# A change to a kernel

A Trainium2 kernel in raw Bass for eight cores. Each change is traced through the code before it is run; then its result is given, and at the end why.

## The inputs

From the reference program:

~~~python
D_MODEL = 1024
BATCH = 4
SEQ = 4096
DEPTH = 2
DEC_BATCH = 128
DEC_SEQ = 4
PAST_LEN = 16384
ATT_HEADS = 8
ATT_KV_HEADS = 2
HEAD_DIM = 64
GROUP = ATT_HEADS // ATT_KV_HEADS
ATT_WIDTH = ATT_HEADS * HEAD_DIM
KV_WIDTH = ATT_KV_HEADS * HEAD_DIM
WINDOW = 128
Q_BLOCK = 128
ROT_DIM = HEAD_DIM // 4
ROPE_THETA = 500000.0
HG_HEADS = 4
HG_DK = 128
HG_DV = 128
HG_KEY_WIDTH = HG_HEADS * HG_DK
HG_VAL_WIDTH = HG_HEADS * HG_DV
HG_CHUNK = 32
MIX_WIDTH = ATT_WIDTH + HG_VAL_WIDTH
IN_WIDTH = ATT_WIDTH + 2 * KV_WIDTH + 2 * HG_KEY_WIDTH + 2 * HG_VAL_WIDTH
D_FF = 4 * D_MODEL
EPS = 1e-6
def setup_inputs(seed: int = 0) -> dict:
    key = jax.random.key(seed)
    ks = jax.random.split(key, 16)
    f32 = jnp.float32
    nrm = lambda k, shape: jax.random.normal(k, shape, dtype=f32)
    return {
        'x_prompt': nrm(ks[0], (BATCH, SEQ, D_MODEL)),
        'x_sample': nrm(ks[1], (DEC_BATCH, DEC_SEQ, D_MODEL)),
        'cache_k': nrm(ks[2], (DEPTH, DEC_BATCH, WINDOW, ATT_KV_HEADS, HEAD_DIM)),
        'cache_v': nrm(ks[3], (DEPTH, DEC_BATCH, WINDOW, ATT_KV_HEADS, HEAD_DIM)),
        'state_hgrn': 0.3 * nrm(ks[4], (DEPTH, DEC_BATCH, HG_HEADS, HG_DK, HG_DV)),
        'attn_norm': 1.0 + 0.02 * nrm(ks[5], (DEPTH, D_MODEL)),
        'w_in': nrm(ks[6], (DEPTH, D_MODEL, IN_WIDTH)) * D_MODEL ** -0.5,
        'att_sinks': 0.5 * nrm(ks[7], (DEPTH, ATT_HEADS)),
        'hgrn_lower_bounds': 0.1 * nrm(ks[8], (DEPTH, HG_KEY_WIDTH)),
        'hgrn_out_norm': 1.0 + 0.02 * nrm(ks[9], (DEPTH, HG_DV)),
        'w_o': nrm(ks[10], (DEPTH, MIX_WIDTH, D_MODEL)) * MIX_WIDTH ** -0.5,
        'mlp_norm': 1.0 + 0.02 * nrm(ks[11], (DEPTH, D_MODEL)),
        'w_up': nrm(ks[12], (DEPTH, D_MODEL, D_FF)) * D_MODEL ** -0.5,
        'w_down': nrm(ks[13], (DEPTH, D_FF, D_MODEL)) * D_FF ** -0.5,
        'final_norm': 1.0 + 0.02 * nrm(ks[14], (D_MODEL,)),
    }
~~~

## The kernel

This version passes the check below. Parts that the changes do not touch are left out, as marked.

~~~python
import numpy as np
from contextlib import ExitStack
import concourse.bass as bass
import concourse.mybir as mybir
from concourse.bass_utils import run_bass_kernel_spmd
F32 = mybir.dt.float32
BF16 = mybir.dt.bfloat16
AF = mybir.ActivationFunctionType
ALU = mybir.AluOpType
AX = mybir.AxisListType
D = 1024
SEQ = 4096
NA = 21
NM = 11
CH = 2
NCH = 3
GS = CH * NCH
NSMP = 16
PAST = 16384
EPS = 1e-6
INW = 2816
DFF = 4096
NPASS = 8
class Prog:
    ENGS = ('pe', 'act', 'dve', 'pool', 'sp')
    def __init__(self, nc, es):
        self.nc = nc
        self.es = es
        self.eng = {'pe': nc.tensor, 'act': nc.scalar, 'dve': nc.vector, 'pool': nc.gpsimd, 'sp': nc.sync}
        self.cnt = {e: 0 for e in self.ENGS}
        self.semh = {k: es.enter_context(nc.semaphore('s_' + k)) for k in self.ENGS}
        self.dma_cnt = {}
        self.last_write = {}
        self.reads_since = {}
        self.seen = {e: {} for e in self.ENGS}
        self.nins = 0
    def _wait(self, e, tok):
        key, val = tok
        if self.seen[e].get(key, 0) >= val:
            return
        self.seen[e][key] = val
        self.eng[e].wait_ge(self.semh[key], val)
    def op(self, e, fn, reads=(), writes=(), dma=None):
        deps = []
        for r in reads:
            if r in self.last_write:
                deps.append(self.last_write[r])
        for w in writes:
            rs = self.reads_since.get(w, ())
            if rs:
                deps.extend(rs)
            elif w in self.last_write:
                deps.append(self.last_write[w])
        mx = {}
        for key, val in deps:
            if key == 'pe' and e == 'pe' and dma is None:
                continue
            if val > mx.get(key, 0):
                mx[key] = val
        for key, val in mx.items():
            self._wait(e, (key, val))
        self.nins += 1
        if dma is None:
            self.cnt[e] += 1
            tok = (e, self.cnt[e])
            fn(self.eng[e]).then_inc(self.semh[e], 1)
        else:
            k = 'dma:' + dma
            if k not in self.semh:
                self.semh[k] = self.es.enter_context(self.nc.semaphore('d%d' % len(self.semh)))
            self.dma_cnt[k] = self.dma_cnt.get(k, 0) + 16
            tok = (k, self.dma_cnt[k])
            fn(self.eng[e]).then_inc(self.semh[k], 16)
        for r in reads:
            self.reads_since.setdefault(r, []).append(tok)
        for w in writes:
            self.last_write[w] = tok
            self.reads_since[w] = []
        return tok
    def wait_for(self, e, keys):
        for r in keys:
            if r in self.last_write:
                self._wait(e, self.last_write[r])
    def barrier(self, skip=()):
        toks = [(k, v) for k, v in self.dma_cnt.items() if not any(k.startswith('dma:' + s) for s in skip)] + \
               [(k, self.cnt[k]) for k in self.ENGS if self.cnt[k]]
        for e in self.ENGS:
            for t in toks:
                self._wait(e, t)
    def emit(self):
        self.barrier()
def bc(ap, axis, shape):
    return ap.unsqueeze(axis).broadcast_to(shape)
def build_program():
    nc = bass.Bass("TRN2", target_bir_lowering=False)
    def din(name, shape, dt=F32):
        return nc.dram_tensor(name, list(shape), dt, kind="ExternalInput").ap()
    def dout(name, shape):
        return nc.dram_tensor(name, list(shape), F32, kind="ExternalOutput").ap()
    def dscr(name, shape):
        return nc.dram_tensor(name, list(shape), F32, kind="Internal").ap()
# ... lines 102 to 108 left out
    fin_g = din("fin_g", [1, D])
    w_in = [din("w_in%d" % i, [D, INW]) for i in range(3)]
    sinks = din("sinks", [3, 8])
    lbraw = din("lbraw", [2, 512])
    onorm = din("onorm", [3, 128])
    w_o = [din("w_o%d" % i, [D, D]) for i in range(3)]
    w_up = [din("w_up%d" % i, [D, DFF]) for i in range(3)]
    w_dn = [din("w_dn%d" % i, [DFF, D]) for i in range(3)]
    c_role = din("c_role", [128, 2])
    c_identf = din("c_identf", [128, 128])
# ... lines 119 to 129 left out
    c_mc0 = din("c_mc0", [128, 128])
    c_mns = din("c_mns", [128, 128])
    y_m = dout("y_m", [NM * 128, D])
    y_c = dout("y_c", [NM * 128, D])
    y_smp = dout("y_smp", [64, D])
    nk_p = dout("nk_p", [2, 128, 128])
    nv_p = dout("nv_p", [2, 128, 128])
    ns_p = dout("ns_p", [2, 4, 128, 128])
    nk_s = dout("nk_s", [2, NSMP, 128, 128])
    nv_s = dout("nv_s", [2, NSMP, 128, 128])
    ns_s = dout("ns_s", [2, NSMP, 4, 128, 128])
    x1 = dscr("x1", [(NA + 1) * 128, D])
    x2 = dscr("x2", [NM * 128, D])
    wub = [nc.dram_tensor("wub%d" % i, [NPASS, 128, 8, 512], BF16, kind="Internal").ap() for i in range(3)]
    wdb = [nc.dram_tensor("wdb%d" % i, [NPASS, 128, 4, D], BF16, kind="Internal").ap() for i in range(3)]
    xp = dscr("xp", [(NA + 2 * NM + 2) * 128, D])
    with ExitStack() as es:
        def sb(name, shape, dt=F32):
            return es.enter_context(nc.sbuf_tensor(name, list(shape), dt))
        def ps(name, shape, dt=F32):
            return es.enter_context(nc.psum_tensor(name, list(shape), dt))
        w_in_sb = sb("w_in_sb", [128, 8, INW], BF16)
        w_o_sb = sb("w_o_sb", [128, 8, D], BF16)
        ring = [(sb("wu%d" % i, [128, 8, 512], BF16), sb("wd%d" % i, [128, 4, D], BF16)) for i in range(2)]
        hTm = sb("hTm", [128, 8, GS * 128], BF16)
        xacc = sb("xacc", [128, GS, D])
        X = [sb("X%d" % i, [128, D]) for i in range(4)]
        uT = [sb("uT%d" % i, [128, 4, 256], BF16) for i in range(2)]
        rl = [sb("rl%d" % i, [128, 256], BF16) for i in range(2)]
        fing = sb("fing", [128, D])
        identf = sb("identf", [128, 128]); identb = sb("identb", [128, 128], BF16)
# ... lines 161 to 171 left out
        EPS_AP = sb("eps_ap", [128, 1])
# ... lines 173 to 180 left out
        FT = [ft[:, i * 512:(i + 1) * 512] for i in range(6)]
        FK = ['ft%d' % i for i in range(6)]
# ... lines 183 to 200 left out
        KC = sb("KC", [128, 1280], BF16)
# ... lines 202 to 204 left out
        S = [sb("S%d" % l, [128, 4, 128]) for l in range(2)]
# ... lines 206 to 208 left out
        KCT = ['mixa', 'mixh']
        vcs = [sb("vcs%d" % i, [128, 4, 2, 65], BF16) for i in range(2)]
        FB = [ps("FB0", [128, 512]), ps("FB1", [128, 512])]
        BB = [ps("BB0", [128, 512]), ps("BB1", [128, 512]), ps("BB2", [128, 512])]
        MB = [ps("MB0", [128, 512]), ps("MB1", [128, 512]), ps("MB2", [128, 512])]
        BK = ['BB0', 'BB1', 'BB2']
        P = Prog(nc, es)
        cnt = {}
        def nxt(k, n=2):
            v = cnt.get(k, 0) % n
            cnt[k] = cnt.get(k, 0) + 1
            return v
        def bfv(bank):
            return bank[:].bitcast(BF16)
        def fb():
            i = nxt('fb')
            return FB[i], 'FB%d' % i
        WGRP = [(0, 512), (512, 768), (768, 1280), (1280, 1792), (1792, 2304), (2304, 2816)]
        def load_w_in(l, order=range(6)):
            for gi in order:
                c0, c1 = WGRP[gi]
                P.op('pool', lambda e: e.dma_start(out=w_in_sb[:, :, c0:c1], in_=w_in[l][:, c0:c1].rearrange("(k p) n -> p k n", p=128)), writes=['w_in_g%d' % gi], dma='lw_in%d' % gi)
        def load_w_o(l):
            for hf in range(2):
                P.op('pool', lambda e: e.dma_start(out=w_o_sb[:, hf * 4:hf * 4 + 4, :], in_=w_o[l][hf * 512:(hf + 1) * 512, :].rearrange("(k p) n -> p k n", p=128)), writes=['w_o%d' % hf], dma='lw_o%d' % hf)
        stored_w = set()
        def load_wu(l, p_, slot):
            wu = ring[slot][0]
            if (l, p_) in stored_w:
                for hf in range(2):
                    P.op('sp', lambda e: e.dma_start(out=wu[:, hf * 4:hf * 4 + 4, :], in_=wub[l][p_][:, hf * 4:hf * 4 + 4, :]),
                         reads=['wub%d_%d' % (l, p_)], writes=['wu%d_%d' % (slot, hf)], dma='lsu%d_%d' % (slot, hf))
                return
            for hf in range(2):
                P.op('pool', lambda e: e.dma_start(out=wu[:, hf * 4:hf * 4 + 4, :], in_=w_up[l][hf * 512:(hf + 1) * 512, p_ * 512:(p_ + 1) * 512].rearrange("(k p) n -> p k n", p=128)),
                     writes=['wu%d_%d' % (slot, hf)], dma='lru%d_%d' % (slot, hf))
        def load_wd(l, p_, slot):
            wd = ring[slot][1]
            if (l, p_) in stored_w:
                for hf in range(2):
                    P.op('sp', lambda e: e.dma_start(out=wd[:, hf * 2:hf * 2 + 2, :], in_=wdb[l][p_][:, hf * 2:hf * 2 + 2, :]),
                         reads=['wdb%d_%d' % (l, p_)], writes=['wd%d_%d' % (slot, hf)], dma='lsd%d_%d' % (slot, hf))
                return
            for hf in range(2):
                P.op('pool', lambda e: e.dma_start(out=wd[:, hf * 2:hf * 2 + 2, :], in_=w_dn[l][p_ * 512 + hf * 256: p_ * 512 + (hf + 1) * 256, :].rearrange("(k p) n -> p k n", p=128)),
                     writes=['wd%d_%d' % (slot, hf)], dma='lrd%d_%d' % (slot, hf))
        def store_w(l, p_, slot):
            wu, wd = ring[slot]
            P.op('sp', lambda e: e.dma_start(out=wub[l][p_], in_=wu[:]), reads=['wu%d_0' % slot, 'wu%d_1' % slot], writes=['wub%d_%d' % (l, p_)], dma='su%d' % slot)
            P.op('sp', lambda e: e.dma_start(out=wdb[l][p_], in_=wd[:]), reads=['wd%d_0' % slot, 'wd%d_1' % slot], writes=['wdb%d_%d' % (l, p_)], dma='sd%d' % slot)
            stored_w.add((l, p_))
        cast_q = [(l, p_, w) for l in (1, 2) for p_ in range(NPASS) for w in range(2)]
        def cast_next():
            if not cast_q:
                return
            l, p_, w = cast_q.pop(0)
            if w == 0:
                P.op('pool', lambda e: e.dma_start(out=wub[l][p_], in_=w_up[l][:, p_ * 512:(p_ + 1) * 512].rearrange("(k p) n -> p k n", p=128)), writes=['wub%d_%d' % (l, p_)], dma='cu%d' % (p_ % 2))
            else:
                P.op('pool', lambda e: e.dma_start(out=wdb[l][p_], in_=w_dn[l][p_ * 512:(p_ + 1) * 512, :].rearrange("(k p) n -> p k n", p=128)), writes=['wdb%d_%d' % (l, p_)], dma='cd%d' % (p_ % 2))
                stored_w.add((l, p_))
        P.op('sp', lambda e: e.dma_start(out=X[0][:], in_=x_a[0:128, :]), writes=['X0'], dma='lX0')
        P.op('pool', lambda e: e.dma_start(out=identb[:], in_=c_identb), writes=['identb'], dma='cb0')
        P.op('pool', lambda e: e.memset(dmy, 0.0), writes=['dmy'])
        P.op('pool', lambda e: e.memset(EPS_AP[:], EPS), writes=['eps_ap'])
        P.op('pool', lambda e: e.dma_start(out=negm[:], in_=c_negm), writes=['negm'], dma='cb1')
        P.op('pool', lambda e: e.dma_start(out=ma[:], in_=c_ma.rearrange("a p n -> p a n")), writes=['ma'], dma='cb9')
        for i in range(3):
            P.op('pool', lambda e: e.memset(vaug[i][:], 1.0), writes=['vaug%d' % i])
        for i in range(2):
            P.op('pool', lambda e: e.memset(vcs[i][:], 1.0), writes=['vcs%d' % i])
        for l in range(2):
            P.op('pool', lambda e: e.memset(S[l][:], 0.0), writes=['S%d' % l])
        load_w_in(0, (0, 1))
        gstage = ft[0:48, 1024:1152]
# ... lines 284 to 286 left out
        for i, (t, d) in enumerate(cl_list):
            P.op('sp', lambda e: e.dma_start(out=t[:], in_=d), writes=[t.name], dma='c%d' % i)
        def load_cs(c0, n):
            P.op('sp', lambda e: e.dma_start(out=cosp[:, 0:n, :], in_=c_cosp[:, c0:c0 + n, :]), writes=['cosp'], dma='l_cos')
            P.op('sp', lambda e: e.dma_start(out=sinp[:, 0:n, :], in_=c_sinp[:, c0:c0 + n, :]), writes=['sinp'], dma='l_sin')
        def load_onb(l):
            P.op('sp', lambda e: e.dma_start(out=onb[:], in_=onorm[l:l + 1, :].partition_broadcast(128)), writes=['onb'], dma='l_onb')
# ... lines 294 to 305 left out
        def lb_start():
            P.op('act', lambda e: e.activation(out=esink[:], in_=esink[:], func=AF.Exp), reads=['esink'], writes=['esink'])
            P.op('dve', lambda e: e.tensor_tensor(out=lb1[:], in0=lbr[:, 0, :], in1=lbr[:, 1, :], op=ALU.subtract), reads=['X3'], writes=['lb1'])
            P.op('act', lambda e: e.activation(out=lb1[:], in_=lb1[:], func=AF.Exp), reads=['lb1'], writes=['lb1'])
            P.op('dve', lambda e: e.tensor_scalar_add(out=lb1[:], in0=lb1[:], scalar1=1.0), reads=['lb1'], writes=['lb1'])
            P.op('dve', lambda e: e.reciprocal(out=lb1[:], in_=lb1[:]), reads=['lb1'], writes=['lb1'])
        def start_loads(step):
            if step < 0:
                return
            if step < 4:
                load_w_in(0, (2 + step,))
            elif step == 4:
                load_w_o(0)
            elif step == 5:
                lb_start()
                load_wu(0, 0, 0)
# ... lines 322 to 331 left out
            def f(e):
                e.activation(out=jk[0:np_], in_=xt.rearrange("p (k t) -> p k t", k=8), func=AF.Square, accum_out=s_[0:np_])
                return e.activation(out=dmy, in_=dmy, func=AF.Copy)
# ... lines 335 to 342 left out
        def make_hT(xt, xkey, gcol, dst, dkeys, np_=128):
            for half in range(2):
                bank, bkey = fb()
                def f(e):
                    ins = None
                    for j in range(4):
                        kc = half * 4 + j
                        ins = e.transpose(bank[:, j * 128:j * 128 + np_], xt[:, kc * 128:(kc + 1) * 128], identf[0:np_, 0:np_])
                    return ins
# ... lines 352 to 356 left out
                yield
        def proj_group(gi):
            c0, c1 = WGRP[gi]
            bank, bkey = fb()
            for hf in range(2):
                def f(e):
                    ins = None
                    for kc in range(hf * 4, hf * 4 + 4):
                        ins = e.matmul(bank[:, 0:c1 - c0], lhsT=hT[:, kc, :], rhs=w_in_sb[:, kc, c0:c1], start=(kc == 0), stop=(kc == 7))
                    return ins
                P.op('pe', f, reads=['hT' + 'ab'[hf], 'w_in_g%d' % gi], writes=[bkey])
            return bank, bkey
        def silu_from(bank, bkey, dst, dkey):
            P.op('act', lambda e: e.activation(out=dst, in_=bank[:], func=AF.Copy, scale=rstd), reads=[bkey, 'rstd'], writes=[dkey])
            P.op('act', lambda e: e.activation(out=e1, in_=dst, func=AF.Exp, scale=-1.0), reads=[dkey], writes=[E1])
            P.op('act', lambda e: e.activation(out=e1, in_=e1, func=AF.Ln, bias=1.0), reads=[E1], writes=[E1])
            P.op('act', lambda e: e.activation(out=e1, in_=e1, func=AF.Exp, scale=-1.0), reads=[E1], writes=[E1])
            P.op('pool', lambda e: e.tensor_tensor(out=dst, in0=dst, in1=e1, op=ALU.mult), reads=[dkey, E1], writes=[dkey])
# ... lines 375 to 387 left out
        def tr_bf(bank, bkey, srcs, skeys, col0=0):
            def f(e):
                ins = None
                for i, s_ in enumerate(srcs):
                    ins = e.transpose(bfv(bank)[:, col0 + i * 128:col0 + i * 128 + 128], s_, identb[:])
                return ins
            P.op('pe', f, reads=list(skeys) + ['identb'], writes=[bkey])
        def lb_ops(kk_, KK_, fg_, FG_, t_, T_, mid):
            P.op('pool', lambda e: e.tensor_scalar(out=kk_, in0=fg_, scalar1=-1.0, scalar2=1.0, op0=ALU.mult, op1=ALU.add), reads=[FG_], writes=[KK_])
            if mid is None:
                return
            if mid:
                P.op('dve', lambda e: e.scalar_tensor_tensor(out=t_, in0=kk_, scalar=mA, in1=lb1[:], op0=ALU.mult, op1=ALU.mult), reads=[KK_, 'lb1', 'role'], writes=[T_])
            else:
                P.op('dve', lambda e: e.tensor_tensor(out=t_, in0=kk_, in1=lb1[:], op=ALU.mult), reads=[KK_, 'lb1'], writes=[T_])
            P.op('pool', lambda e: e.tensor_tensor(out=kk_, in0=kk_, in1=t_, op=ALU.subtract), reads=[KK_, T_], writes=[KK_])
            P.op('pool', lambda e: e.tensor_tensor(out=fg_, in0=fg_, in1=t_, op=ALU.add), reads=[FG_, T_], writes=[FG_])
# ... lines 405 to 470 left out
            def fbg(e):
                ins = None
                for h in range(4):
                    ins = e.matmul(bank[:, h * 16:h * 16 + 16], lhsT=fg[:, h * 128:(h + 1) * 128], rhs=ind_ap, start=True, stop=True)
                return ins
# ... lines 476 to 482 left out
        def finish_g(l, g, bank, bkey):
            pv4 = bank[:].rearrange("p (h c) -> p h c", h=4)
            P.op('dve', lambda e: e.tensor_tensor(out=den[:], in0=pv4[:, :, 64], in1=esink[:, l, 4 * g:4 * g + 4], op=ALU.add), reads=[bkey, 'esink'], writes=['den'])
            P.op('dve', lambda e: e.reciprocal(out=rden[:], in_=den[:]), reads=['den'], writes=['rden'])
            P.op('dve', lambda e: e.tensor_tensor(out=mix[:, g * 256:(g + 1) * 256].rearrange("p (h d) -> p h d", h=4), in0=pv4[:, :, 0:64],
                                                  in1=bc(rden[:], 2, [128, 4, 64]), op=ALU.mult), reads=[bkey, 'rden'], writes=['mixa'])
        def hg_norm(par):
            po, pk = BB[2], BK[2]
            def fsq(e):
                for h in range(4):
                    e.activation(out=atm[:, h, :], in_=po[:, h * 128:(h + 1) * 128], func=AF.Square, accum_out=sso[:, h:h + 1])
                return e.activation(out=dmy, in_=dmy, func=AF.Copy)
# ... lines 495 to 497 left out
            def fmx(e):
                ins = None
                for h in range(4):
                    ins = e.scalar_tensor_tensor(out=mix[:, 512 + h * 128:512 + (h + 1) * 128], in0=po[:, h * 128:(h + 1) * 128], scalar=rso[:, h:h + 1],
                                                 in1=gate[par][:, h * 128:(h + 1) * 128], op0=ALU.mult, op1=ALU.mult)
                return ins
# ... lines 504 to 516 left out
                    def fw(e):
                        ins = None
                        for kc in range(hf * 4, hf * 4 + 4):
                            ins = e.matmul(bank[:], lhsT=mixT[:, kc, :], rhs=w_o_sb[:, kc, half * 512:(half + 1) * 512], start=(kc == 0), stop=(kc == 7))
                        return ins
# ... lines 522 to 547 left out
            def fa(e):
                ins = None
                for h in range(4):
                    for i in range(4):
                        ins = e.matmul(BB[0][0:32 * (i + 1), h * 128 + 32 * i:h * 128 + 32 * i + 32], lhsT=Kc[i][:, h, :], rhs=qeT[:, h, 32 * i:32 * i + 32], start=True, stop=True)
                return ins
# ... lines 554 to 560 left out
            def fu(e):
                ins = None
                for h in range(4):
                    ins = e.matmul(BB[1][:, h * 128:(h + 1) * 128], lhsT=kd[par][:, h * 128:(h + 1) * 128], rhs=vhc[:, h * 128:(h + 1) * 128], start=True, stop=True)
                return ins
            P.op('pe', fu, reads=['kd%d' % par, vhk], writes=[BK[1]])
            def fupd(e):
                ins = None
                for h in range(4):
                    ins = e.scalar_tensor_tensor(out=S[0][:, h, :], in0=S[0][:, h, :], scalar=bgc[:, h, 13:14], in1=BB[1][:, h * 128:(h + 1) * 128], op0=ALU.mult, op1=ALU.add)
                return ins
# ... lines 572 to 575 left out
            def fo(e):
                ins = None
                for h in range(4):
                    ins = e.matmul(BB[2][:, h * 128:(h + 1) * 128], lhsT=atm[:, h, :], rhs=vhc[:, h * 128:(h + 1) * 128], start=(h == 0), stop=False, skip_group_check=True)
                for h in range(4):
                    ins = e.matmul(BB[2][:, h * 128:(h + 1) * 128], lhsT=qeTs[:, h, :], rhs=Sp[:, h, :], start=False, stop=(h == 3), skip_group_check=True)
                return ins
# ... lines 583 to 591 left out
                    def fsc(e):
                        e.matmul(BB[psi][:], lhsT=kT[kp][64 * g:64 * g + 64, :], rhs=qT[par][64 * g:64 * g + 64, :, :], start=True, stop=False)
                        return e.matmul(BB[psi][:], lhsT=identb[:], rhs=bc(negm[:, mk, :], 1, [128, 4, 128]), start=False, stop=True)
# ... lines 595 to 599 left out
                    def fpv_emit(psi=psi, kp=kp, bi=bi, g=g):
                        def fpv(e):
                            ins = None
                            for hh in range(4):
                                ins = e.matmul(BB[2][:, hh * 128:hh * 128 + 65], lhsT=pT[psi][:, hh, :], rhs=vaug[kp][:, g, :],
                                               start=(bi == 0 and hh == 0), stop=(bi == nb - 1), skip_group_check=True)
                            return ins
                        P.op('pe', fpv, reads=['pT%d' % psi, 'vaug%d' % kp], writes=[BK[2]])
                        if bi == nb - 1:
                            finish_g(l, g, BB[2], BK[2])
# ... lines 610 to 614 left out
        def fence(a, b):
            P.op('pool', lambda e: e.memset(sst_[:, 10:11], 0.0), reads=[], writes=list(a) + list(b) + ['dmy2'])
        def ld_v(sl, c):
            for g in range(2):
                P.op('pool', lambda e: e.dma_start(out=vcs[c % 2][:, :, g, 0:64], in_=cv[sl, c * 4:(c + 1) * 4, :, g * 64:(g + 1) * 64].rearrange("j k d -> k j d")),
                     reads=['vcs%d' % (c % 2)] if g else [], writes=['vcs%d' % (c % 2)], dma='l_vc%d_%d' % (c % 2, g))
        def B_sample(t):
# ... lines 622 to 628 left out
            SK = ['sst0', 'sst1', 'sst2', 'sst3', 'sst4', 'sbf0', 'sbf1', 'qeTm0', 'qeTm1']
# ... lines 630 to 634 left out
            def fa(e):
                ins = None
                for h in range(4):
                    ins = e.matmul(BB[0][:, h * 128:(h + 1) * 128], lhsT=Kc[3][:, h, :], rhs=qeT[:, h, :], start=True, stop=True)
                return ins
# ... lines 640 to 642 left out
            def fo(e):
                ins = None
                for h in range(4):
                    ins = e.matmul(BB[2][:, h * 128:(h + 1) * 128], lhsT=atm[:, h, :], rhs=vhc[:, h * 128:(h + 1) * 128], start=(h == 0), stop=False, skip_group_check=True)
                return ins
            P.op('pe', fo, reads=['atm', vhk], writes=[BK[2]])
            yield 1
            FTS = FK + ['Kc0', 'Kc1', 'Kc2', 'Kc3', 'Sp']
# ... lines 651 to 654 left out
            def ld_st(j):
                s_ = j % 5
                P.op('sp', lambda e: e.dma_start(out=sst[s_], in_=st_in[sl, j].rearrange("h k v -> k h v")), writes=['sst%d' % s_], dma='l_st%d' % s_)
# ... lines 658 to 678 left out
                def foi(e):
                    ins = None
                    for h in range(4):
                        ins = e.matmul(BB[2][0:64, h * 128:(h + 1) * 128], lhsT=qeTm[q_][:, h, :], rhs=sbf[q_][:, h, :], start=False, stop=(j == NSMP - 1), skip_group_check=True)
                    return ins
# ... lines 684 to 686 left out
                def fu(e):
                    ins = None
                    for h in range(4):
                        ins = e.matmul(bank[:, h * 128:(h + 1) * 128], lhsT=atm[:, h, :], rhs=vhc[:, h * 128:(h + 1) * 128], start=True, stop=True)
                    return ins
# ... lines 692 to 694 left out
                    def fpv(e):
                        ins = None
                        for hh in range(4):
                            ins = e.matmul(BB[g][:, hh * 128:hh * 128 + 65], lhsT=pT[g][:, hh, :], rhs=vcs[c % 2][:, j % 4, g, :], start=(j == 0 and hh == 0), stop=False, skip_group_check=True)
                        return ins
# ... lines 700 to 718 left out
                def fpv(e):
                    ins = None
                    for hh in range(4):
                        ins = e.matmul(BB[g][:, hh * 128:hh * 128 + 65], lhsT=pT[g][:, hh, :], rhs=vaug[t['kv']][:, g, :], start=False, stop=True, skip_group_check=True)
                    return ins
# ... lines 724 to 763 left out
            def fbg(e):
                ins = None
                for h in range(4):
                    ins = e.matmul(BB[2][:, h * 16:h * 16 + 16], lhsT=fgp[:, h * 128:(h + 1) * 128], rhs=indp[:], start=True, stop=True)
                return ins
# ... lines 769 to 773 left out
            def fu(e):
                ins = None
                for h in range(4):
                    ins = e.matmul(BB[par][:, h * 128:(h + 1) * 128], lhsT=kd[par][:, h * 128:(h + 1) * 128], rhs=vh[par][:, h * 128:(h + 1) * 128], start=True, stop=True)
                return ins
            P.op('pe', fu, reads=['kd%d' % par, 'vh%d' % par], writes=[BK[par]])
            def fup(e):
                ins = None
                for h in range(4):
                    ins = e.scalar_tensor_tensor(out=S[1][:, h, :], in0=S[1][:, h, :], scalar=bg[par][:, h, 13:14], in1=BB[par][:, h * 128:(h + 1) * 128], op0=ALU.mult, op1=ALU.add)
                return ins
# ... lines 785 to 790 left out
        par_ = [0]
        def add(kind, **kw):
            t = dict(kind=kind, smp=False, sl=None, last=False, pmask=1, scale_S=False, xs=len(tiles) % 3, k=len(tiles), **{})
            t.update(kw)
            if kind != 'K':
                t['g'] = xo[0]
                xo[0] += 1
            tiles.append(t)
            return t
        kv_ = [0]
        def kvn():
            v = kv_[0]
            kv_[0] = (v + 1) % 3
            return v
        def flip():
            p = par_[0]
            par_[0] = 1 - p
            return p
# ... lines 809 to 818 left out
        gtile = [t for t in tiles if t['kind'] != 'K']
        SEGS = []
        for pt_ in (0, 1, 3):
            tl_ = [t for t in gtile if t['part'] == pt_]
            SEGS.append([tl_[o:o + CH] for o in range(0, len(tl_), CH)])
        def can_load(t):
            if t['part'] in (0,):
                return True
            if t['part'] == 1:
                return ('x1', t['i']) in stored
            if t['part'] == 2:
                return ('x1', t['i']) in stored
            if t['smp']:
                return ('x1', NA) in stored
            return ('x2', t['i']) in stored
        def load_x(t):
# ... lines 835 to 837 left out
            def ld(dst, key, src, dma, rk=()):
                P.op('sp', lambda e: e.dma_start(out=dst, in_=src), reads=list(rk), writes=[key], dma=dma)
            if t['smp']:
                P.op('pool', lambda e: e.dma_start(out=X[3][:].bitcast(BF16).rearrange("p (j d) -> p j d", j=NSMP), in_=ck[t['sl']].rearrange("j k d -> k j d")), writes=['X3'], dma='l_kc')
                ld_v(t['sl'], 0)
                ld_v(t['sl'], 1)
                P.op('dve', lambda e: e.memset(xt[64:128, :], 0.0), writes=[xkey])
                ld(xt[0:64, :], xkey, x_smp if t['part'] == 0 else x1[NA * 128:NA * 128 + 64, :], dm, [] if t['part'] == 0 else ['x1_%d' % NA])
            elif t['part'] == 0:
                if t['k'] > 0:
                    ld(xt[:], xkey, x_a[i * 128:(i + 1) * 128, :], dm)
            elif t['part'] == 1:
                ld(xt[:], xkey, x_m[i * 128:(i + 1) * 128, :], dm)
                ld(X[3][:], 'X3', x1[i * 128:(i + 1) * 128, :], 'lX3', ['x1_%d' % i])
            elif t['part'] == 2:
                ld(xt[:], xkey, x1[i * 128:(i + 1) * 128, :], dm, ['x1_%d' % i])
            else:
# ... lines 855 to 857 left out
        def blend_x(t):
            xt, xkey = X[t['xs']], 'X%d' % t['xs']
            if t['smp'] or t['part'] in (0, 2):
                return
            if t['part'] == 3:
                P.op('pool', lambda e: e.tensor_scalar(out=xt[:], in0=xt[:], scalar1=mB, scalar2=None, op0=ALU.mult), reads=['role', xkey], writes=[xkey])
                if NM + t['i'] >= NA:
                    return
            P.op('dve', lambda e: e.scalar_tensor_tensor(out=xt[:], in0=X[3][:], scalar=mA, in1=xt[:], op0=ALU.mult, op1=ALU.add), reads=['X3', 'role', xkey], writes=[xkey])
        BLOCKED = 'blocked'
        loaded = set()
        def want_x(k):
            if k < len(tiles) and k not in loaded and can_load(tiles[k]):
                loaded.add(k)
                load_x(tiles[k])
        RATE = {0: 0.62, 1: 0.6, 3: 0.8, 4: 0.45}
        RATE_K, RATE_S, RATE_F = 0.85, 1.8, 1.8
        rate = [0.0]
        def mixer():
            n = len(tiles)
            def start_F(k):
                while k not in loaded:
# ... lines 880 to 883 left out
                blend_x(t)
                if k > 0 and tiles[k - 1]['part'] != t['part']:
                    if t['part'] == 1:
                        load_cs(NA, NM)
                    elif t['part'] == 2:
                        load_cs(NA + NM, NM)
                        P.op('sp', lambda e: e.dma_start(out=cosp[:, NM, :], in_=c_cosp[:, NA - 1, :]), writes=['cosp'], dma='l_cos2')
                        P.op('sp', lambda e: e.dma_start(out=sinp[:, NM, :], in_=c_sinp[:, NA - 1, :]), writes=['sinp'], dma='l_sin2')
                    if t['part'] in (1, 3):
                        load_onb(t['l'])
                if t['smp']:
                    P.op('sp', lambda e: e.dma_start(out=nk_s[t['sl'], :, 0:124, :], in_=ck[t['sl'], :, 4:128, :]), dma='o_ckc')
                    P.op('sp', lambda e: e.dma_start(out=nv_s[t['sl'], :, 0:124, :], in_=cv[t['sl'], :, 4:128, :]), dma='o_cvc')
            def Fg(k):
                yield from start_F(k)
                if not tiles[k]['smp']:
                    want_x(k + 1)
                if k == 0:
                    for n_, r in enumerate(F_tile(tiles[0])):
                        start_loads(n_ - 3)
                        yield r
                    return
                yield from F_tile(tiles[k])
            def switch_w(k):
                if k + 1 < n and tiles[k + 1]['l'] != tiles[k]['l']:
                    load_w_in(tiles[k + 1]['l'], (3, 4, 1, 0, 2, 5) if tiles[k + 1]['kind'] == 'K' else range(6))
            def switch_o(k):
                if k + 1 < n and tiles[k + 1]['l'] != tiles[k]['l']:
                    load_w_o(tiles[k + 1]['l'])
            rate[0] = 0.0
            yield from Fg(0)
            k = 0
            while k < n:
                t = tiles[k]
                rate[0] = RATE_K if t['kind'] == 'K' else RATE_S if t['smp'] else RATE[4 if t['part'] == 3 and t['i'] > 5 else t['part']]
                nx = tiles[k + 1] if k + 1 < n else None
                if t['kind'] == 'K':
                    ks = []
                    kk_ = k
                    while True:
                        if kk_ < n and tiles[kk_]['kind'] == 'K' and (not ks or (len(ks) < 2 and ks[0][1] >= 5)):
                            while kk_ not in loaded:
                                want_x(kk_)
                                if kk_ not in loaded:
                                    yield BLOCKED
                            if kk_ == k:
                                yield from start_F(k)
                            want_x(kk_ + 1)
                            ks.append([K_tile(tiles[kk_]), 0])
                            kk_ += 1
                        if not ks:
# ... lines 935 to 945 left out
                    for (a, b_, ka_, kb_) in [(S[0][:].rearrange("p h d -> p (h d)"), S[1][:].rearrange("p h d -> p (h d)"), 'S0', 'S1'),
# ... lines 947 to 949 left out
                        P.op('dve', lambda e: e.scalar_tensor_tensor(out=a, in0=b_, scalar=mB, in1=a, op0=ALU.mult, op1=ALU.add), reads=[ka_, kb_, 'role'], writes=[ka_])
                    rate[0] = RATE_F
                    yield from Fg(k)
                    continue
                gb = B_sample(t) if t['smp'] else B_tile(t)
                alone = t['smp'] or nx is None or nx['kind'] == 'K' or nx['l'] != t['l']
                if alone and not t['smp']:
                    rate[0] = RATE_S
                if k + 1 < n:
                    switch_w(k)
                if alone:
# ... lines 961 to 963 left out
                    k += 1
                    if nx is not None and nx['kind'] != 'K':
                        rate[0] = RATE_F
                        yield from Fg(k)
                    continue
                gf = Fg(k + 1)
                f_done = False
# ... lines 971 to 985 left out
        wait_fin = set()
        def later(n_, fn):
            later_q.append((state['tick'] + n_, fn))
        def run_later(force=False):
            i_ = 0
            while i_ < len(later_q):
                if force or later_q[i_][0] <= state['tick']:
                    later_q.pop(i_)[1]()
                else:
                    i_ += 1
        def rows(t):
            return 64 if t['smp'] else 128
        def epilogue(t, slot):
            xk_, np_, i = 'xa%d' % slot, rows(t), t['i']
            xt = xacc[0:np_, slot, :]
            if t['part'] == 0:
                r0 = i * 128
                P.op('sp', lambda e: e.dma_start(out=x1[r0:r0 + np_, :], in_=xt), reads=[xk_], writes=['x1_%d' % i], dma='oa%d' % slot)
                stored.add(('x1', i))
                return
            if t['part'] == 1:
                P.op('sp', lambda e: e.dma_start(out=x2[i * 128:(i + 1) * 128, :], in_=xt), reads=[xk_], writes=['x2_%d' % i], dma='oa%d' % slot)
                stored.add(('x2', i))
            def fin1():
                stats(xt, xk_, frs[0:np_], 'frs', np_, sskey='ssm', ssap=ssm, slot=slot)
            def fin2():
                P.op('dve', lambda e: e.scalar_tensor_tensor(out=xt, in0=xt, scalar=frs[0:np_], in1=fing[0:np_, :], op0=ALU.mult, op1=ALU.mult), reads=[xk_, 'frs', 'fing'], writes=[xk_])
                yd = y_smp if t['smp'] else (y_m if t['part'] == 1 else y_c)[i * 128:(i + 1) * 128, :]
                P.op('sp', lambda e: e.dma_start(out=yd, in_=xt), reads=[xk_], dma='oy%d' % slot)
            def fin():
                fin1()
                fin2()
                wait_fin.discard(slot)
            wait_fin.add(slot)
            later(2, fin)
        def prologue(t, slot, done):
            np_ = rows(t)
            xk_ = 'xa%d' % slot
            xt = xacc[0:np_, slot, :]
            P.op('sp', lambda e: e.dma_start(out=xt, in_=xp[t['g'] * 128:t['g'] * 128 + np_, :]), reads=['xp%d' % t['g']], writes=[xk_], dma='la%d' % slot)
            def st():
                stats(xt, xk_, None, None, np_, sq=(rr2[0:np_, slot:slot + 1], 'rr2_%d' % slot), sskey='ssm', ssap=ssm, slot=slot)
            def tr():
                for _ in make_hT(xacc[0:np_, slot, :], xk_, 3 + t['l'], hTm[:, :, slot * 128:slot * 128 + np_], ['hm%d' % slot, 'hm%d' % slot], np_):
                    pass
                done()
            later(16, st)
            later(20, tr)
        def mlp():
            nseg = len(SEGS)
            prev = None
            def downs_of(pv):
# ... lines 1038 to 1042 left out
                for j_, t_ in enumerate(pc['tiles']):
                    s_ = pc['slot'] * CH + j_
                    np_ = rows(t_)
                    for half in range(2):
                        def dn(s_=s_, half=half, off=off, np_=np_, t_=t_, j_=j_):
                            wd = ring[pslot][1]
                            di = nxt('mb', 3)
                            def fdn(e):
                                ins = None
                                for fc in range(4):
                                    ins = e.matmul(MB[di][0:np_, :], lhsT=uT[pui][:, fc, off:off + np_], rhs=wd[:, fc, half * 512:(half + 1) * 512], start=(fc == 0), stop=(fc == 3))
                                return ins
                            P.op('pe', fdn, reads=['uT%d' % pui, 'wd%d_0' % pslot, 'wd%d_1' % pslot], writes=['MB%d' % di])
                            P.op('dve', lambda e: e.scalar_tensor_tensor(
                                out=xacc[0:np_, s_, half * 512:(half + 1) * 512], in0=MB[di][0:np_, :], scalar=rr2[0:np_, s_:s_ + 1],
                                in1=xacc[0:np_, s_, half * 512:(half + 1) * 512], op0=ALU.mult, op1=ALU.add),
                                reads=['MB%d' % di, 'rr2_%d' % s_, 'xa%d' % s_], writes=['xa%d' % s_])
                            if plast and half == 1:
                                epilogue(t_, s_)
                                if j_ == len(pc['tiles']) - 1:
                                    free.append(pc['slot'])
                        out.append(dn)
                    off += np_
                return out
            def ups_of(c, slot_w, ui):
                out = []
                c0 = c['slot'] * CH * 128
                ntok = sum(rows(t_) for t_ in c['tiles'])
                hk = ['hm%d' % (c['slot'] * CH + j_) for j_ in range(len(c['tiles']))]
                for fc in range(4):
                    def up(fc=fc):
                        wu = ring[slot_w][0]
                        ri = nxt('rl')
                        bi = nxt('mb', 3)
                        def fup(e):
                            ins = None
                            for kc in range(8):
                                ins = e.matmul(MB[bi][:, 0:ntok], lhsT=wu[:, kc, fc * 128:(fc + 1) * 128], rhs=hTm[:, kc, c0:c0 + ntok], start=(kc == 0), stop=(kc == 7))
                            return ins
                        P.op('pe', fup, reads=['wu%d_0' % slot_w, 'wu%d_1' % slot_w] + hk, writes=['MB%d' % bi])
                        P.op('act', lambda e: e.activation(out=rl[ri][:, 0:ntok], in_=MB[bi][:, 0:ntok], func=AF.Relu), reads=['MB%d' % bi], writes=['rl%d' % ri])
                        P.op('dve', lambda e: e.tensor_tensor(out=uT[ui][:, fc, 0:ntok], in0=rl[ri][:, 0:ntok], in1=rl[ri][:, 0:ntok], op=ALU.mult), reads=['rl%d' % ri], writes=['uT%d' % ui])
                    out.append(up)
                return out, ntok
            def emit_blocks(ups, downs, ntok):
                nu, nd = len(ups), len(downs)
                iu = idn = 0
                while iu < nu or idn < nd:
                    if iu < nu and (idn >= nd or iu * max(nd, 1) <= idn * nu):
                        ups[iu]()
                        iu += 1
# ... lines 1094 to 1099 left out
            for si, seg in enumerate(SEGS):
# ... lines 1101 to 1103 left out
                free = list(range(NCH))
                p_ = 0
                loaded_next = True
                while todo or active or prev is not None:
                    while todo and free and all(t_['g'] in ready for t_ in todo[0]):
                        sl_ = next((f_ for f_ in free if not any(f_ * CH + j_ in wait_fin for j_ in range(CH))), None)
                        if sl_ is None:
                            break
                        free.remove(sl_)
                        c = dict(tiles=todo.pop(0), slot=sl_, n=0, wait=0)
                        c['wait'] = len(c['tiles'])
                        def done(c=c):
                            c['wait'] -= 1
                        for j_, t_ in enumerate(c['tiles']):
                            prologue(t_, sl_ * CH + j_, done)
                        active.append(c)
                    run_c = [c for c in active if c['wait'] == 0]
                    if not run_c:
                        if prev is not None:
                            dl = downs_of(prev)
                            prev = None
                            yield from emit_blocks([], dl, 0)
                        elif active or wait_fin:
                            if later_q:
                                later_q.pop(0)[1]()
                            yield 0.3
                        elif todo:
                            yield BLOCKED
                        continue
                    q = state['q']
                    slot_w = q % 2
                    more = bool(todo) or any(c['n'] < 7 for c in run_c) or any(c['wait'] for c in active)
                    nxt_l, nxt_p = (l, (p_ + 1) % NPASS) if more else ((SEGS[si + 1][0][0]['l'], 0) if si + 1 < nseg else (None, 0))
                    for ci, c in enumerate(run_c):
                        ui = nxt('u')
                        ups, ntok = ups_of(c, slot_w, ui)
                        n_b = 0
                        for us in emit_blocks(ups, downs_of(prev), ntok):
                            n_b += 1
                            if ci == 0 and n_b == 3 and nxt_l is not None:
                                load_wu(nxt_l, nxt_p, (q + 1) % 2)
                            if l == 0 and n_b == 3 and ci == len(run_c) - 1 and q > 9:
                                cast_next()
                                cast_next()
                            yield us
                        if ci == 0 and nxt_l is not None:
                            load_wd(nxt_l, nxt_p, (q + 1) % 2)
                            if (l, p_) not in stored_w:
                                store_w(l, p_, slot_w)
                        c['n'] += 1
                        prev = (c, slot_w, ui, c['n'] == NPASS)
                    active = [c for c in active if c['n'] < NPASS]
                    state['q'] += 1
                    p_ = (p_ + 1) % NPASS
            while later_q:
                run_later(True)
        gm, gl_ = mixer(), mlp()
# ... lines 1161 to 1163 left out
        while m_on or l_on:
# ... lines 1165 to 1167 left out
            if m_on:
                try:
# ... lines 1170 to 1172 left out
                    else:
                        moved = True
                        debt += rate[0]
                except StopIteration:
                    m_on = False
            if not m_on:
                debt = 1.0
            while debt > 0 and l_on:
                try:
                    r = next(gl_)
# ... lines 1183 to 1195 left out
def _consts(role):
# ... lines 1197 to 1207 left out
    c['c_role'] = np.tile(np.array([[1.0, 0.0] if role == 0 else [0.0, 1.0]], np.float32), (128, 1))
# ... lines 1209 to 1234 left out
    col = 0
    for ci in range(1, 4):
        for cj in range(ci + 1):
            indp[32 * cj + 16:32 * ci + 16, col] = 1.0
            col += 1
    for ci in range(4):
# ... lines 1241 to 1250 left out
_CACHE = {}
def kernel(x_prompt, x_sample, cache_k, cache_v, state_hgrn, attn_norm, w_in, att_sinks,
# ... lines 1253 to 1259 left out
    attn_norm, w_in, att_sinks, hgrn_out_norm, w_o, mlp_norm, w_up, w_down, final_norm = map(
        f, (attn_norm, w_in, att_sinks, hgrn_out_norm, w_o, mlp_norm, w_up, w_down, final_norm))
# ... lines 1262 to 1287 left out
    R = res.results
# ... lines 1289 to 1299 left out
~~~

## The check

Each version is built for the chip and then run in the instruction-level simulator with its race detector on. The run must end, and the outputs must be finite and agree with the reference within bounds. A version can fail by a data race, a semaphore race, a deadlock, NaN or inf, wrong values, a read of memory that it has not written, or a refusal by the build. The simulator fills memory that was never written with NaN and refuses most reads of bytes that still belong to an earlier tile.

## Change 1, to the kernel above

~~~diff
--- before.py
+++ after.py
@@ -142,6 +142,8 @@
     x2 = dscr("x2", [NM * 128, D])
     wub = [nc.dram_tensor("wub%d" % i, [NPASS, 128, 8, 512], BF16, kind="Internal").ap() for i in range(3)]
     wdb = [nc.dram_tensor("wdb%d" % i, [NPASS, 128, 4, D], BF16, kind="Internal").ap() for i in range(3)]
+    winb = [nc.dram_tensor("winb%d" % i, [128, 8, INW], BF16, kind="Internal").ap() for i in range(3)]
+    wob = [nc.dram_tensor("wob%d" % i, [128, 8, D], BF16, kind="Internal").ap() for i in range(3)]
     xp = dscr("xp", [(NA + 2 * NM + 2) * 128, D])
     with ExitStack() as es:
         def sb(name, shape, dt=F32):
@@ -227,9 +229,15 @@
         def load_w_in(l, order=range(6)):
             for gi in order:
                 c0, c1 = WGRP[gi]
+                if l > 0:
+                    P.op('sp', lambda e: e.dma_start(out=w_in_sb[:, :, c0:c1], in_=winb[l][:, :, c0:c1]), reads=['winb%d_%d' % (l, gi)], writes=['w_in_g%d' % gi], dma='lsi%d' % gi)
+                    continue
                 P.op('pool', lambda e: e.dma_start(out=w_in_sb[:, :, c0:c1], in_=w_in[l][:, c0:c1].rearrange("(k p) n -> p k n", p=128)), writes=['w_in_g%d' % gi], dma='lw_in%d' % gi)
         def load_w_o(l):
             for hf in range(2):
+                if l > 0:
+                    P.op('sp', lambda e: e.dma_start(out=w_o_sb[:, hf * 4:hf * 4 + 4, :], in_=wob[l][:, hf * 4:hf * 4 + 4, :]), reads=['wob%d' % l], writes=['w_o%d' % hf], dma='lso%d' % hf)
+                    continue
                 P.op('pool', lambda e: e.dma_start(out=w_o_sb[:, hf * 4:hf * 4 + 4, :], in_=w_o[l][hf * 512:(hf + 1) * 512, :].rearrange("(k p) n -> p k n", p=128)), writes=['w_o%d' % hf], dma='lw_o%d' % hf)
         stored_w = set()
         def load_wu(l, p_, slot):
@@ -257,15 +265,27 @@
             P.op('sp', lambda e: e.dma_start(out=wub[l][p_], in_=wu[:]), reads=['wu%d_0' % slot, 'wu%d_1' % slot], writes=['wub%d_%d' % (l, p_)], dma='su%d' % slot)
             P.op('sp', lambda e: e.dma_start(out=wdb[l][p_], in_=wd[:]), reads=['wd%d_0' % slot, 'wd%d_1' % slot], writes=['wdb%d_%d' % (l, p_)], dma='sd%d' % slot)
             stored_w.add((l, p_))
-        cast_q = [(l, p_, w) for l in (1, 2) for p_ in range(NPASS) for w in range(2)]
+        cast_q = []
+        cast_done = []
+        for l_ in (1, 2):
+            cast_q += [(l_, gi, 'i') for gi in range(6)] + [(l_, 0, 'o')] + [(l_, p_, w) for p_ in range(NPASS) for w in range(2)]
         def cast_next():
             if not cast_q:
                 return
             l, p_, w = cast_q.pop(0)
-            if w == 0:
-                P.op('pool', lambda e: e.dma_start(out=wub[l][p_], in_=w_up[l][:, p_ * 512:(p_ + 1) * 512].rearrange("(k p) n -> p k n", p=128)), writes=['wub%d_%d' % (l, p_)], dma='cu%d' % (p_ % 2))
+            cnm = 'cast%d' % (len(cast_done) % 6)
+            if len(cast_done) >= 6:
+                P.wait_for('pool', [cast_done[-6]])
+            cast_done.append(('winb%d_%d' % (l, p_)) if w == 'i' else ('wob%d' % l) if w == 'o' else ('w%sb%d_%d' % ('ud'[w], l, p_)))
+            if w == 'i':
+                c0, c1 = WGRP[p_]
+                P.op('pool', lambda e: e.dma_start(out=winb[l][:, :, c0:c1], in_=w_in[l][:, c0:c1].rearrange("(k p) n -> p k n", p=128)), writes=['winb%d_%d' % (l, p_)], dma=cnm)
+            elif w == 'o':
+                P.op('pool', lambda e: e.dma_start(out=wob[l], in_=w_o[l].rearrange("(k p) n -> p k n", p=128)), writes=['wob%d' % l], dma=cnm)
+            elif w == 0:
+                P.op('pool', lambda e: e.dma_start(out=wub[l][p_], in_=w_up[l][:, p_ * 512:(p_ + 1) * 512].rearrange("(k p) n -> p k n", p=128)), writes=['wub%d_%d' % (l, p_)], dma=cnm)
             else:
-                P.op('pool', lambda e: e.dma_start(out=wdb[l][p_], in_=w_dn[l][p_ * 512:(p_ + 1) * 512, :].rearrange("(k p) n -> p k n", p=128)), writes=['wdb%d_%d' % (l, p_)], dma='cd%d' % (p_ % 2))
+                P.op('pool', lambda e: e.dma_start(out=wdb[l][p_], in_=w_dn[l][p_ * 512:(p_ + 1) * 512, :].rearrange("(k p) n -> p k n", p=128)), writes=['wdb%d_%d' % (l, p_)], dma=cnm)
                 stored_w.add((l, p_))
         P.op('sp', lambda e: e.dma_start(out=X[0][:], in_=x_a[0:128, :]), writes=['X0'], dma='lX0')
         P.op('pool', lambda e: e.dma_start(out=identb[:], in_=c_identb), writes=['identb'], dma='cb0')
@@ -915,7 +935,7 @@
             k = 0
             while k < n:
                 t = tiles[k]
-                rate[0] = RATE_K if t['kind'] == 'K' else RATE_S if t['smp'] else RATE[4 if t['part'] == 3 and t['i'] > 5 else t['part']]
+                rate[0] = RATE_K if t['kind'] == 'K' else RATE_S if t['smp'] else 0.45 if t['part'] == 0 and t['i'] < 5 else RATE[4 if t['part'] == 3 and t['i'] > 5 else t['part']]
                 nx = tiles[k + 1] if k + 1 < n else None
                 if t['kind'] == 'K':
                     ks = []
@@ -1017,7 +1037,7 @@
                 fin2()
                 wait_fin.discard(slot)
             wait_fin.add(slot)
-            later(2, fin)
+            later(12 if t['part'] == 1 else 2, fin)
         def prologue(t, slot, done):
             np_ = rows(t)
             xk_ = 'xa%d' % slot
@@ -1142,7 +1162,7 @@
                             n_b += 1
                             if ci == 0 and n_b == 3 and nxt_l is not None:
                                 load_wu(nxt_l, nxt_p, (q + 1) % 2)
-                            if l == 0 and n_b == 3 and ci == len(run_c) - 1 and q > 9:
+                            if n_b == 3 and ci == len(run_c) - 1 and q > 8:
                                 cast_next()
                                 cast_next()
                             yield us
~~~

### Trace

1. The hunks, in order.
- Hunk 1 adds DRAM scratch `winb[i]` [128, 8, INW] and `wob[i]` [128, 8, D], both bf16.
- Hunk 2: for `l > 0`, `load_w_in` and `load_w_o` load from `winb`/`wob` on `sp`, with read keys `winb%d_%d`, `wob%d` and new semaphores `lsi0..5`, `lso0..1`.
- Hunk 3: `cast_q` grows from 32 to 46 entries; all casts share six semaphores `cast0..5`; a `P.wait_for('pool', [cast_done[-6]])` is added.
- Hunk 4: `rate` is 0.45 instead of 0.62 for part-0 tiles with `i < 5`.
- Hunk 5: `fin` is delayed 12 ticks for part 1.
- Hunk 6: the cast trigger drops `l == 0` and moves from `q > 9` to `q > 8`.

2. Legality. The casts go float32 DRAM to bf16 DRAM on `pool`. The Trainium skill, page "DMA: Bandwidth & Descriptors", states that a cast during DMA belongs to the GpSimd queue, so the engine is right. The `sp` loads are bf16 to bf16. Shapes: `winb[l][:, :, c0:c1]` is [128, 8, c1-c0], as is the rearranged `w_in[l][:, c0:c1]` and the slice of `w_in_sb`. `wob[l]` is [128, 8, 1024], matching `w_o[l]` with k = 8. One sp load has 128×8 runs of at most 1 KiB over 16 engines, 64 each, far under 65,535. SBUF and PSUM do not grow. Semaphores: +6 +2 +6 −4 = +10. Nothing is refused here.

3. Cast semaphores. `cnm` is formed before the append. Cast 0 uses `cast0`, cast 5 uses `cast5`. Cast 6: length 6, `cast0`, and `cast_done[-6]` is entry 0, whose key `winb1_0` has token (`dma:cast0`, 16); pool waits for 16, then issues, giving 32. Cast 7 (`wub1_0`): `cast1`, waits on entry 1. Cast 45: 45 % 6 = 3, waits on entry 39, 39 % 6 = 3. Do the names match the write keys? `'w%sb%d_%d' % ('ud'[w], l, p_)` gives `wub1_0` and `wdb1_0`, as written by the DMAs. If `store_w` rewrote such a key first, the token would be another semaphore's; that case is taken in step 6. Otherwise each `cast` semaphore has one DMA in flight, which is what the same skill page advises: when a second DMA in flight shares the semaphore, its increments can fill the first one's count before that one has landed.

4. The new loads' ordering. `op` takes a read dependency only `if r in self.last_write`. The old MLP loads are guarded by `if (l, p_) in stored_w` and fall back to the float32 source. The new branches test only `if l > 0`. So if `load_w_in(1)` is emitted before the casts of `winb1_*`, there is no wait and the source has not been written. The question is therefore one of emission order: are the casts emitted before their first reads?

5. Counting the casts. Two casts are emitted per pass with `q > 8`, provided the last chunk yields three blocks; `ups_of` makes four. Queue positions: 0–5 `winb1`, 6 `wob1`, 7–22 `wub1`/`wdb1`, 23–28 `winb2`, 29 `wob2`, 30–45 `wub2`/`wdb2`. Pass q emits positions 2(q−9) and 2(q−9)+1. So `winb1` is complete at q = 11, `wob1` at q = 12, layer-1 MLP weights at q = 20, `winb2` at q = 23 (positions 28, 29, which includes `wob2`), and the queue empties at q = 31.

6. The first reads. `switch_w(k)` calls `load_w_in` at the last tile of a layer, before that tile's back half.
- Segment 0 holds the part-0 tiles: `x1` has NA + 1 = 22 blocks, so about 11 chunks of two, each needing 8 passes, with NCH = 3 slots. That is 88 chunk-passes and at least 30 passes.
- When the mixer reaches the last part-0 tile, q must be past 11. Chunks become ready every two tiles, and early passes run with one chunk (4 ups and 4 downs), so q climbs fast at first. The mixer grants `debt += rate[0]` per step over some 21 tiles. The units of debt and the steps per tile are in left-out lines, so the exact q cannot be formed. The passing rates let the MLP follow the mixer through 30 or more passes across part 0 and into part 1; q ≥ 12 is under half of that. Hunk 4 takes 0.17 per step from five tiles, of which the first two have no ready chunk.
- For layer 2: a part-1 tile loads only when `('x1', t['i']) in stored`, set in `epilogue` after eight passes. Tile 10 sits in chunk 5; with three slots, chunks 0–2, then 3–5, give q ≥ 15 at that point. Part-2 tiles also need `x1`, and step 5 asks for q ≥ 23. The tile list is left out, but `switch_w` has its own load order for a next tile of kind `K` and is not called after the K tiles, so the change to layer 2 falls before them. The hard bound is 15; the need is 23; the gap is closed only by the rate-driven progress over the tiles of part 0 and part 1. By then about 32 tiles of MLP credit have been granted, against 22 tiles of segment-0 work lasting 30 or more passes, so q ≥ 23 is likely.
- `store_w` against casts: layer-1 MLP weights are first fetched at the end of segment 0, q ≥ 29, after q = 20; `stored_w` holds them and `store_w` is skipped. Layer 2 is fetched after segment 1, at least 8 passes later, beyond q = 31. No key is written twice.

7. Reuse of `lsi`/`lso`. The layer-2 load writes `w_in_g%d`; its dependencies are `reads_since`, the PE matmuls of layer 1, which themselves waited for `lsi` = 16. So the second increment follows the first wait. If K tiles do not read every group and the layer changed twice without a read, the branch `elif w in self.last_write` waits on the earlier DMA token. Both branches order it. The blocking wait now sits on `sp` rather than `pool`: sp waits on PE tokens and cast tokens already emitted, and every wait in `Prog` points to an earlier-emitted instruction, so no cycle forms. Pool's removed loads carried waits on PE only for `w_in_sb`/`w_o_sb`; other pool ops take their own dependencies by key.

8. Hunk 5. `fin` is queued for 12 ticks. The slot is appended to `free` at once, but the chooser skips a slot with `f_ * CH + j_ in wait_fin`, and `fin` discards it only after `fin2`. With nothing to run, the branch `elif active or wait_fin` pops `later_q`. `run_later` scans the whole list, so order of due times does not matter. `fin1` and `fin2` run together, so `frs` and `ssm` are not interleaved. `fin2` writes `xa%d` after the `x2` store through `reads_since`. `stats` is left out. The final `while later_q` drains what remains. Slot reuse stays closed.

9. Output and end. `P.barrier` covers every key in `dma_cnt`, including the casts; `emit` calls it with no skip list, though the line that calls `emit` is not printed.

10. Weighing. Legality, semaphore sharing, deadlock and slot reuse close on printed lines. The riskiest new access is the sp read of `winb[2]` (then `winb[1]`, `wob`), which has no guard like `stored_w`. It is closed by `reads=['winb%d_%d' % (l, gi)]` together with the trigger `q > 8`, provided q has reached 23 at the second layer switch and 12 at the first. The counts of step 6 make that probable without proving it. If it fell short, the first failure would be a read of unwritten DRAM. The forecast is a pass.

Verdict before the run: it passes the check (chance of passing: 66 in 100).

### Result

The version passed the check. It also gave the right result on a Trainium2 chip.

## Why change 1 passed

A near version failed with a semaphore race:

~~~text
SemaphoreRace: SP (I-29802) waits for semaphore $170 d70 >= 112, which can be met by Pool (I-14368) (incremented it to 112) and also by Pool (I-15204) (incremented it to 128): on hardware the wait may pass after either.
~~~

From that version to this one:

~~~diff
--- before.py
+++ after.py
@@ -267,4 +267,5 @@
             stored_w.add((l, p_))
         cast_q = []
+        cast_done = []
         for l_ in (1, 2):
             cast_q += [(l_, gi, 'i') for gi in range(6)] + [(l_, 0, 'o')] + [(l_, p_, w) for p_ in range(NPASS) for w in range(2)]
@@ -273,13 +274,17 @@
                 return
             l, p_, w = cast_q.pop(0)
+            cnm = 'cast%d' % (len(cast_done) % 6)
+            if len(cast_done) >= 6:
+                P.wait_for('pool', [cast_done[-6]])
+            cast_done.append(('winb%d_%d' % (l, p_)) if w == 'i' else ('wob%d' % l) if w == 'o' else ('w%sb%d_%d' % ('ud'[w], l, p_)))
             if w == 'i':
                 c0, c1 = WGRP[p_]
-                P.op('pool', lambda e: e.dma_start(out=winb[l][:, :, c0:c1], in_=w_in[l][:, c0:c1].rearrange("(k p) n -> p k n", p=128)), writes=['winb%d_%d' % (l, p_)], dma='ci%d' % (p_ % 2))
+                P.op('pool', lambda e: e.dma_start(out=winb[l][:, :, c0:c1], in_=w_in[l][:, c0:c1].rearrange("(k p) n -> p k n", p=128)), writes=['winb%d_%d' % (l, p_)], dma=cnm)
             elif w == 'o':
-                P.op('pool', lambda e: e.dma_start(out=wob[l], in_=w_o[l].rearrange("(k p) n -> p k n", p=128)), writes=['wob%d' % l], dma='co')
+                P.op('pool', lambda e: e.dma_start(out=wob[l], in_=w_o[l].rearrange("(k p) n -> p k n", p=128)), writes=['wob%d' % l], dma=cnm)
             elif w == 0:
-                P.op('pool', lambda e: e.dma_start(out=wub[l][p_], in_=w_up[l][:, p_ * 512:(p_ + 1) * 512].rearrange("(k p) n -> p k n", p=128)), writes=['wub%d_%d' % (l, p_)], dma='cu%d' % (p_ % 2))
+                P.op('pool', lambda e: e.dma_start(out=wub[l][p_], in_=w_up[l][:, p_ * 512:(p_ + 1) * 512].rearrange("(k p) n -> p k n", p=128)), writes=['wub%d_%d' % (l, p_)], dma=cnm)
             else:
-                P.op('pool', lambda e: e.dma_start(out=wdb[l][p_], in_=w_dn[l][p_ * 512:(p_ + 1) * 512, :].rearrange("(k p) n -> p k n", p=128)), writes=['wdb%d_%d' % (l, p_)], dma='cd%d' % (p_ % 2))
+                P.op('pool', lambda e: e.dma_start(out=wdb[l][p_], in_=w_dn[l][p_ * 512:(p_ + 1) * 512, :].rearrange("(k p) n -> p k n", p=128)), writes=['wdb%d_%d' % (l, p_)], dma=cnm)
                 stored_w.add((l, p_))
         P.op('sp', lambda e: e.dma_start(out=X[0][:], in_=x_a[0:128, :]), writes=['X0'], dma='lX0')
~~~

The weak place was the completion semaphores of the pool casts. The Trainium skill, page "DMA: Bandwidth & Descriptors", states that when two DMAs in flight share a semaphore, the later one's increments can fill the count before the earlier one has landed. Here cast n uses `cast%d` with n % 6, and `P.wait_for('pool', [cast_done[-6]])` holds pool until cast n−6, on the same semaphore, reaches its full count. Each semaphore has one DMA in flight.

The near version lacked that wait. Casts write distinct keys, so `op` orders none of them. In the message 112 and 128 are the 7th and 8th increments of 16. `ci%d` gets 6 increments each (96), `co` gets 2 (32), `cu%d` and `cd%d` get 8 each (128). So d70 is a `cu` or `cd` semaphore, the two pool DMAs are layer-2 casts with `p_` 4 and 6 or 5 and 7, and I-29802 is likely the `sp` wait of `load_wu` or `load_wd`. Message and skill page agree.

The kernel before the change has the same `cu%d`/`cd%d` names and no such wait. No printed line orders those casts; only two passes of distance separate them, and why that version passed is not shown.

The trace in hindsight. Step 3 decided it: entry n−6 shares `cast%d` with entry n, and pool waits on it. Step 10 ranked the `winb[2]` read as riskiest; the near run points to the cast semaphores instead.

Step 2, "128×8 runs of at most 1 KiB", holds for `winb` only; a `wob` load moves 128×4 rows of 2 KiB. Legality is unaffected.

Step 5's counts hold (q = 11, 12, 20, 23, 31). Step 6 rested on a guess about left-out scheduling lines; the pass settles that the casts are emitted before the `winb` and `wob` loads, an order fixed at build. Steps 8 and 9 rested on left-out `stats` and the closing call.

To carry over. When a change adds or reschedules DMAs that write different keys but rotate over shared semaphores, check that each next DMA on that semaphore is ordered after the previous DMA's full count, as by a wait on the issuing engine, or after every wait for that count. When a load reads scratch through a key that only waits `if r in self.last_write`, count that the writer is emitted first.
